# A change to a kernel

A Trainium2 kernel in raw Bass. Each change is traced through the code before it is run; then its result is given, and at the end why.

## The inputs

From the reference program:

~~~python
D_MODEL = 1024
BATCH = 1
SEQ = 2048
DEPTH = 1
HEAD_DIM = 64
RWKV_HEADS = 8
RWKV_WIDTH = RWKV_HEADS * HEAD_DIM
DECAY_LORA = 32
AAA_LORA = 32
ATTN_HEADS = 8
ATTN_WIDTH = ATTN_HEADS * HEAD_DIM
MIX_WIDTH = RWKV_WIDTH + ATTN_WIDTH
Q_RANK = 256
KV_RANK = 128
IDX_HEADS = 4
IDX_DIM = 64
TOPK_MAX = 256
Q_BLOCK = 128
NORM_EPS = 1e-6
LN_EPS = 1e-5
GN_EPS = 64e-5
SHIFT_SIZES = [RWKV_WIDTH, RWKV_WIDTH, RWKV_WIDTH, DECAY_LORA, AAA_LORA]
SHIFT_COLS = sum(SHIFT_SIZES)
IN_SIZES = [SHIFT_COLS, RWKV_WIDTH, Q_RANK, KV_RANK, IDX_DIM, IDX_HEADS, ATTN_WIDTH]
IN_COLS = sum(IN_SIZES)
SHIFT_SPLITS = np.cumsum(SHIFT_SIZES)[:-1].tolist()
IN_SPLITS = np.cumsum(IN_SIZES)[:-1].tolist()
N_MIXERS = 2
N_MEM = 256
MIX_WIDTH_2 = D_MODEL
MEM_HEADS = 4
MEM_WIDTH = MIX_WIDTH_2 // 4
MEM_HEAD_DIM = MEM_WIDTH // MEM_HEADS
MAIN_WIDTH = MIX_WIDTH_2 - MEM_WIDTH
MLA_HEADS = 12
QK_NOPE = 64
QK_ROPE = 32
V_HEAD = MAIN_WIDTH // MLA_HEADS
Q_LORA = (3 * D_MODEL) // 8
def setup_inputs(seed=0):
    out = dict(first_inputs(seed))
    for name, value in second_inputs(seed + 1).items():
        if name != "x":
            out[name + "_2"] = value
    return out
def setup_inputs(seed=0):
    import zlib
    import numpy as np
    out = dict(_drawn_inputs(seed))
    spreads = {}
    factors = {'k_k': 8.0,
     'gn_g': 2.846,
     'gn_b': 7.29,
     'q_norm_g': 6.982,
     'kv_norm_g': 8.0,
     'kidx_g': 7.654,
     'kidx_b': 8.0,
     'norm_g_l0_2': 8.0,
     'q_norm_g_l0_2': 8.0,
     'kv_norm_g_l0_2': 8.0,
     'mem_norm_g_l0_2': 8.0,
     'final_norm_g_2': 2.791}
    for name, (base, spread) in spreads.items():
        noise = np.random.default_rng([zlib.crc32(name.encode()), seed]).standard_normal(out[name].shape)
        drawn = base * np.exp(spread * noise) if base else spread * noise
        out[name] = __import__('jax').numpy.asarray(drawn.astype(out[name].dtype))
    for name, factor in factors.items():
        out[name] = (out[name] * factor).astype(out[name].dtype)
    return out
~~~

## The kernel

This version passes the check below. Parts that the changes do not touch are left out, as marked.

~~~python
import math
from contextlib import ExitStack
import numpy as np
import concourse.bass as bass
from concourse import mybir
F32 = mybir.dt.float32
FR = mybir.dt.float32r
BF16 = mybir.dt.bfloat16
I32 = mybir.dt.int32
ALU = mybir.AluOpType
ACT = mybir.ActivationFunctionType
AX = mybir.AxisListType.X
T = 2048
D = 1024
NT = T // 128
# ... lines 16 to 19 left out
N_EARLY = 4
# ... lines 21 to 33 left out
class Book:
# ... lines 35 to 39 left out
    def close(self):
        self.open = None
# ... lines 42 to 46 left out
        self.name, self.sem, self.by, self.at, self.book = name, sem, by, {}, book
    def up(self, *key):
        if not self.sem.known:
            assert key not in self.at, (self.name, key)
            self.sem.count += self.by
            self.at[key] = self.sem.count
            self.book.note("up", (id(self), key))
        return self.sem.handle, self.by
# ... lines 55 to 58 left out
    def then_inc(self, sem, by):
        return self
def each(ap):
    return math.prod(ap.shape[1:])
class Desk:
# ... lines 64 to 70 left out
    def wait_ge(self, signal, *key):
        if any(isinstance(k, int) and k < 0 for k in key):
            return
        if self.e is None:
            self.book.note("wait", (id(signal), key))
            return
        value = signal.at[key]
        if self.past.get(signal.sem, 0) < value:
            self.past[signal.sem] = value
            self.e.wait_ge(signal.sem.handle, value)
# ... lines 81 to 91 left out
    def dma(self, out, src):
        return self.e.dma_start(out, src) if self.e else self.idle(0.1, "dma")
    def mm(self, out, a, b, start=True, stop=True):
        if not self.e:
            part = (2 if a.shape[0] <= 64 else 1) * (2 if each(a) <= 64 else 1)
            return self.idle(0.00048 * each(b) / (2 if a.shape[0] <= 64 else 1) if a.dtype == FR else 0.03 + 0.0019 * max(64, each(b)) / part)
        return self.e.matmul(out, a, b, start=start, stop=stop, skip_group_check=True)
    def turn(self, out, src, ident):
        return self.e.transpose(out, src, ident) if self.e else self.idle(0.17)
    def act(self, out, src, f, bias=0.0, scale=1.0, acc=None):
        if not self.e:
            table = {ACT.Sqrt: "root", ACT.Exp: "exp", ACT.Tanh: "exp"}.get(f)
            return self.idle(0.1 + 0.00098 * each(out) + (0.19 if acc is not None else 0.0), table)
        if acc is None:
            return self.e.activation(out, src, f, bias=bias, scale=scale)
        return self.e.activation(out, src, f, bias=bias, scale=scale, accum_out=acc)
    def tt(self, out, a, b, op):
        return self.e.tensor_tensor(out, a, b, op) if self.e else self.vector(out)
    def ts(self, out, a, s1, s2, op0, op1=None):
        if not self.e:
            return self.vector(out)
        if op1 is None:
            return self.e.tensor_scalar(out, a, s1, None, op0)
        return self.e.tensor_scalar(out, a, s1, s2, op0, op1)
    def stt(self, out, a, s, b, op0, op1):
        if not self.e:
            return self.vector(out)
        return self.e.scalar_tensor_tensor(out=out, in0=a, scalar=s, in1=b, op0=op0, op1=op1)
# ... lines 120 to 123 left out
    def recip(self, out, a):
        return self.e.reciprocal(out, a) if self.e else self.vector(out, 0.15, 0.0063)
    def reduce(self, out, a, op, negate=False):
        return self.e.tensor_reduce(out, a, AX, op, negate=negate) if self.e else self.vector(a)
# ... lines 128 to 140 left out
class Order:
# ... lines 142 to 144 left out
    def bank(self, k, n=0):
# ... lines 146 to 154 left out
    def settle(self):
        place = {k: n for n, k in enumerate(self.pieces)}
        made = {x[1] for parts in self.books.values() for _, items in parts for x in items if x[0] == "up"}
        lanes = {}
        for engine, parts in self.books.items():
# ... lines 160 to 165 left out
        free, table, at = {e: 0.0 for e in lanes}, {e: "exp" for e in lanes}, {}
# ... lines 167 to 171 left out
        while any(lanes[e] for e in lanes):
# ... lines 173 to 196 left out
            last = t
            for y in items:
                if y[0] == "claim":
                    some = sorted((empty(n), n) for n in range(len(used)) if empty(n) is not None)[:len(y[1])]
# ... lines 201 to 205 left out
            for y in items:
                if y[0] == "op":
# ... lines 208 to 211 left out
                    last = t + (7.0 if y[2] == "dma" else 0.2)
# ... lines 213 to 218 left out
def spread(ap, n):
    return ap.unsqueeze(2).broadcast_to([ap.shape[0], ap.shape[1], n])
# ... lines 221 to 225 left out
def program(nc, A):
    ctx = ExitStack()
    with ctx:
# ... lines 229 to 246 left out
        big = ctx.enter_context(nc.psum_tensor("psum", [128, 4096], F32))
        bank = [big[:, 512 * i:512 * i + 512] for i in range(8)]
        scratch = {}
        for name, shape in (("q", [768, T]), ("sg", [512, T]), ("gaT", [512, T]), ("bon", [512, T]), ("ckvT", [128, T]), ("kidx", [128, T]),
# ... lines 251 to 253 left out
            scratch[name] = nc.dram_tensor("scr_" + name, shape, F32, kind="Internal").ap()
        for name, rows in (("hT", D), ("c2", 640), ("qn", 768), ("qr", 384), ("kn", 768)):
            for part in ("h", "l"):
                scratch[name + part] = nc.dram_tensor(f"scr_{name}{part}", [rows, T], F32, kind="Internal").ap()
        for name, rows in (("krr", 64), ("qm", 256), ("cos", 128), ("sin", 128)):
            scratch[name] = nc.dram_tensor("scr_" + name, [rows, T], F32, kind="Internal").ap()
        scratch["keys"] = nc.dram_tensor("scr_keys", [16, 128, 2, 512], F32, kind="Internal").ap()
        scratch["bias"] = nc.dram_tensor("scr_bias", [N_EARLY, 128, 1024], BF16, kind="Internal").ap()
        scratch["mrow"] = nc.dram_tensor("scr_mrow", [48, 4, 128], F32, kind="Internal").ap()
        def feat(name):
            return scratch[name].rearrange("(k p) t -> p k t", p=128)
# ... lines 265 to 276 left out
        class Stack:
            def __init__(self):
                self.c = ExitStack()
            def sb(self, name, shape, dt=F32):
                return self.c.enter_context(nc.sbuf_tensor(name, shape, dt))
            def two(self, name, shape, dt=F32, n=2):
                return [self.sb(f"{name}{i}", shape, dt) for i in range(n)]
# ... lines 284 to 297 left out
        SA = Stack()
# ... lines 299 to 304 left out
        under = Stack()
# ... lines 306 to 308 left out
        raw = SA.two("raw", [128, 4, 512])
# ... lines 310 to 356 left out
        def weave(weight, *lists):
            marked = []
            for n, x in enumerate(lists):
                at, all_ = 0.0, sum(weight(k) for k in x)
# ... lines 361 to 557 left out
        early.bank = lambda k, e: bank[4 + e]
# ... lines 559 to 666 left out
        def before(k, n=1):
# ... lines 668 to 767 left out
        def pe_a(q):
            q.wait_ge(d_cst)
            for k in q.pieces(turns_a):
# ... lines 771 to 786 left out
                elif what in ("half", "p"):
# ... lines 788 to 791 left out
                    h, wh, wl = xc[c % 2], wah[s % 4], wal[s % 4]
# ... lines 793 to 854 left out
        def act_a(q):
# ... lines 856 to 859 left out
            for k in q.pieces(turns_a):
# ... lines 861 to 925 left out
                elif what == "sum":
# ... lines 927 to 931 left out
                    q.act(rs[:, :], bank[small[k][0]], ACT.Sqrt, bias=eps[:, n // 2:n // 2 + 1],
                          scale=(1.0 / 256, 1.0 / 128, 1.0 / 64)[n]).then_inc(*a_act.up("sqrt", c, n))
# ... lines 934 to 1214 left out
        sb, two = P2.sb, P2.two
# ... lines 1216 to 1253 left out
        bias = two("bias", [128, T], BF16, n=3)
# ... lines 1255 to 1260 left out
        mx = two("mx", [128, 8], n=4)
# ... lines 1262 to 1376 left out
        late.bank = turns_2.bank
# ... lines 1378 to 1471 left out
        def pe_2(q):
            for k in q.pieces(turns_2):
# ... lines 1474 to 1580 left out
                elif what in ("gn0", "gn1", "gn2"):
                    i = k[1]
                    last = {"gn0": "yc", "gn1": "gv", "gn2": "yn"}[what]
# ... lines 1584 to 1662 left out
        def act_2(q):
            for k in q.pieces(turns_2):
# ... lines 1665 to 1697 left out
                elif what == "exp":
                    b, x = k[1:]
                    N = 128 * (nth(b) + 1)
                    for e in range(2):
                        p = Pb[pbuf(x, e)][:, 0:N]
                        q.wait_ge(t_dve, "max", b, x, e)
                        q.act(p, p, ACT.Exp, bias=mx[pbuf(x, e)][:, 4:5],
                              acc=sums(b)[:, 2 * x + e:2 * x + e + 1]).then_inc(*t_act.up("exp", b, x, e))
# ... lines 1706 to 1917 left out
        class Mix:
            def __init__(self, name, source, weight, resid, gain, top):
# ... lines 1920 to 1922 left out
                if top:
# ... lines 1924 to 1931 left out
                    later = two(f"{name}_r", [128, D])
# ... lines 1933 to 1945 left out
                    self.rest = sb(f"{name}_rest", [128, 512])
                    self.cs = two(f"{name}_cs", [128, 512])
# ... lines 1948 to 1958 stand in the diff
                    self.spare = two(f"{name}_s", [128, 2, 512], FR) + [sb(f"{name}_s2", [128, 2, 512])]
                    self.yh = two(f"{name}_yh", [128, 8, 128], FR)
                    self.yl = two(f"{name}_yl", [128, 8, 128], FR)
                    self.junk = sb(f"{name}_j", [128, D], BF16)
# ... lines 1963 to 1966 left out
                if top:
                    self.raw = [x[:, :] for x in self.o + self.g + self.x[1:3]]
                else:
                    self.raw = [x[:, :] for x in self.o[2:3] + self.g + early + self.o[0:1]]
                S.c.close()
                self.top = top
# ... lines 1973 to 1979 stand in the diff
                    order += [("half", last, 0), ("half", last, 1)]
# ... lines 1981 to 1987 stand in the diff
                        order += [("y", n), ("split", n), ("x", n)]
# ... lines 1989 to 2000 stand in the diff
                        if top:
                            order += [("second", n - 1), ("turn", n - 1, 0), ("turn", n - 1, 1), ("keep", n - 1)]
                    if top and n == 13:
# ... lines 2004 to 2012 stand in the diff
                return slice(128 * n, 128 * n + 128)
            def kept(self, i):
                if i < 4:
                    sl = slice(128 * i, 128 * i + 128)
                    return hc[0][:, 0, :, sl], hc[0][:, 1, :, sl]
                return self.hh[i % 2][:, :, :], self.hl[i % 2][:, :, :]
        def weight_upper(q, M, c):
            q.wait_ge(M.d_w[c], c)
# ... lines 2021 to 2027 stand in the diff
                q.wait_ge(e_dve, "y", 2 * i + 1)
            q.wait_ge(M.pe, "mm", i - 2, 1)
            q.act(M.yh[i % 2][:, :, :], M.y[i % 3][:, :, :], ACT.Copy).then_inc(*M.act.up("yh", i))
        def y_lower(q, M, i):
            q.wait_ge(M.act, "yh", i)
# ... lines 2033 to 2038 stand in the diff
                    c = k[1]
                    if c == 6 and M.top:
# ... lines 2041 to 2055 stand in the diff
                    if i == 10 and M.top:
                        q.dma(raw_w[0][:, :, :], A["w_in2"][0]).then_inc(*d_w4[0].up(0))
                elif k[0] == "x":
                    i = k[1]
                    if M.top and i == 0:
                        continue
                    if M.top and i in (1, 2):
                        q.wait_ge(M.dve, "wl", 5 + i)
# ... lines 2064 to 2079 left out
                elif k[0] == "keep" and k[1] > 3:
# ... lines 2081 to 2084 left out
                    q.dma(feat("hTh")[:, :, sl], M.hh[i % 2].bitcast(F32)[:, :, :]).then_inc(*M.d_hh[i % 2].up(i))
                    q.wait_ge(M.dve, "hl", i, 1)
                    q.wait_ge(M.d_hl[i % 2], max(i - 2, 3) if i > 5 else -1)
                    q.dma(feat("hTl")[:, :, sl], M.hl[i % 2].bitcast(F32)[:, :, :]).then_inc(*M.d_hl[i % 2].up(i))
# ... lines 2089 to 2106 left out
                    q.wait_ge(M.d_cs[e], 3)
            for i in range(NT - 3, NT):
# ... lines 2109 to 2127 stand in the diff
                    i, n = k[1], k[2]
                    b = bank[2 * (i % 2) + n]
                    h, l = M.yh[i % 2], M.yl[i % 2]
                    sl = slice(512 * n, 512 * n + 512)
# ... lines 2132 to 2140 stand in the diff
                    t.then_inc(*M.pe.up("mm", i, n))
                elif k[0] == "turn":
# ... lines 2143 to 2153 left out
        def mix_act(q, M):
            q.dma(M.gf[:, :], M.gain).then_inc(*M.d_g.up())
            if M.top:
                q.dma(M.g2[:, :], A["g_row2"]).then_inc(*M.d_g2.up())
            if M.top:
                q.dma(M.raw[7], M.weight[7]).then_inc(*M.d_w[7].up(7))
            for k in q.pieces(M.order):
                if k[0] == "w":
# ... lines 2162 to 2167 stand in the diff
                    i = k[1]
                    q.wait_ge(M.dve, "o", i, 1)
                    q.wait_ge(M.act, "sq", i - 1)
                    q.act(M.junk[:, :], M.o[i % 3][:, :], ACT.Square, acc=M.ss[:, i:i + 1]).then_inc(*M.act.up("sq", i))
                elif k[0] == "second":
# ... lines 2173 to 2175 left out
                    q.act(M.hjunk[:, :], M.g[i % 3][:, :], ACT.Square, acc=M.hss[:, i:i + 1]).then_inc(*M.act.up("hsq", i))
                elif k[0] == "turn":
# ... lines 2178 to 2181 left out
                    q.act(M.kept(i)[0][:, 4 * j:4 * j + 4, :], quads(bank[4 + (2 * i + j) % 4]), ACT.Copy).then_inc(*M.act.up("hh", i, j))
                elif k[0] == "first4":
                    q.wait_ge(M.dve, "arg", 3, 1)
                    q.wait_ge(d_w4[0], 0)
                    q.act(w4h[0][:, :, :], raw_w[0][:, :, :], ACT.Copy).then_inc(*b_act.up("wh", 0))
# ... lines 2187 to 2191 left out
        def mix_dve(q, M):
            for k in q.pieces(M.order):
# ... lines 2194 to 2205 stand in the diff
                    i, n = k[1], k[2]
                    sl = slice(512 * n, 512 * n + 512)
# ... lines 2208 to 2246 left out
                elif k[0] == "angle" and k[3] == 1:
# ... lines 2248 to 2266 left out
                    q.stt(M.rest[:, :], M.turns[:, :], -c1, M.ang[:, :], ALU.mult, ALU.add).then_inc(*M.dve.up("rest1", c, f))
                    q.wait_ge(M.dve, "rest1", c, f)
                    q.stt(M.rest[:, :], M.turns[:, :], -c2, M.rest[:, :], ALU.mult, ALU.add).then_inc(*M.dve.up("rest2", c, f))
# ... lines 2270 to 2273 left out
                    q.ts(M.rest[:, :], M.rest[:, :], 3.1415925, -3.1415925, ALU.min, ALU.max).then_inc(*M.dve.up("arg", c, f))
        def mix_pool(q, M):
# ... lines 2276 to 2283 stand in the diff
                    q.ts(M.ss[:, NT + i:NT + i + 1], M.ss[:, i:i + 1], 1.0 / D, 1e-6, ALU.mult, ALU.add).then_inc(*M.pool.up("ms", i))
                    q.wait_ge(M.pool, "ms", i)
                    q.tt(M.ss[:, 2 * NT + i:2 * NT + i + 1], M.ss[:, NT + i:NT + i + 1], neghalf[:, 0:1],
                         ALU.pow).then_inc(*M.pool.up("rs", i))
                elif k[0] == "second":
# ... lines 2289 to 2329 left out
        for half_ in range(2):
# ... lines 2331 to 2343 left out
            at = order_4.index(("p", s0, 2 * half_ + 1))
# ... lines 2345 to 2409 left out
        def pe_4(q):
            for k in order_4:
                if k[0] == "p":
# ... lines 2413 to 2415 left out
                    h, wh, wl = hc[c % 3], w4h[s % 5], w4l[s % 5]
# ... lines 2417 to 2442 left out
        def act_4(q):
            for k in order_4:
# ... lines 2445 to 2486 left out
                elif k[0] == "sum":
# ... lines 2488 to 2492 left out
                    q.act(z4[:, :], bank[5 + n % 2], ACT.Sqrt, bias=half[:, 20:21],
                          scale=1.0 / (256 if g else 384)).then_inc(*b_act.up("sqrt", g, c))
# ... lines 2495 to 2550 left out
        vm = P6.sb("vm", [128, 2, 256])
        SH = Stack()
# ... lines 2553 to 2561 left out
        rot1 = SH.two("rot1", [128, 512])
        rot2 = SH.two("rot2", [128, 512])
        eh = SH.two("eh", [128, 512], FR, n=5)
        wqh = SH.sb("wqh", [128, 12, 3, 128], FR)
        wql = SH.sb("wql", [128, 12, 3, 128], FR)
# ... lines 2567 to 2572 stand in the diff
        d_sel = landing("sel")
        SH.c.close()
        P6.c.close()
        H0.c.close()
# ... lines 2577 to 2598 left out
        after = order_h.index(("qr", 3, 1))
# ... lines 2600 to 2650 left out
        def sp_heads(q):
            for k in q.pieces(turns_h):
# ... lines 2653 to 2667 left out
                elif k[0] in ("qn", "qr2", "kn"):
# ... lines 2669 to 2671 left out
                    rows = slice(128 * t, 128 * t + 128)
# ... lines 2673 to 2876 left out
        def pool_heads(q):
            for k in q.pieces(turns_h):
# ... lines 2879 to 2882 left out
                q.ts(mss[:, 2 + i:3 + i], mss[:, i:i + 1], 1.0 / D, 1e-6, ALU.mult, ALU.add).then_inc(*m_pool.up("ms", i))
                q.wait_ge(m_pool, "ms", i)
                q.tt(mss[:, 4 + i:5 + i], mss[:, 2 + i:3 + i], neghalf[:, 0:1], ALU.pow).then_inc(*m_pool.up("rs", i))
        S5 = Stack()
# ... lines 2887 to 2892 left out
        for x, some in (("KNh", KNh), ("KNl", KNl), ("QNl", QNl), ("QRl", QRl), ("QNh", QNh), ("QNl", QNl), ("QRh", QRh), ("QRl", QRl)):
# ... lines 2894 to 2896 left out
        all5 = [S5.two(f"all{i}", [128, 2, 512]) for i in range(2)]
        rc5 = S5.sb("rc5", [128, 4, 128])
        Pm = S5.two("Pm", [128, 512])
        PTm = S5.two("PTm", [128, 4, 128])
        mx5 = S5.two("mx5", [128, 8], n=4)
# ... lines 2902 to 2907 stand in the diff
        msc = 0.125
        d_knh, d_knl, d_qnh, d_qnl, d_qrh, d_qrl = (landings("knh", 2), landings("knl", 2), landings("qnh", 3), landings("qnl", 3),
                                                    landings("qrh", 3), landings("qrl", 3))
        d_gat, d_y5, d_qm, d_gam = landings("gat", 2), landings("y5", 2), landings("qm", 2), landings("gam", 2)
        d_neg, d_mrow = landings("neg", 2), landings("mrow", 4)
        q_pe, q_act, q_dve, q_pool = signal("q_pe"), signal("q_act"), signal("q_dve"), signal("q_pool")
        e_pe, e_act, e_dve = signal("e_pe"), signal("e_act"), signal("e_dve")
        NUN = 24
        NST = 8 * NUN
# ... lines 2917 to 2920 left out
        order_5 = [("gat", 0), ("load", 1)]
        passes = passes[16:]
        for g in range(NST + 8):
# ... lines 2924 to 2934 left out
            order_5 += with_row(now[:many - 1])
            if 1 < g < NST + 2:
# ... lines 2937 to 2945 stand in the diff
                if r == 1:
                    order_5.append(("fold", u - 1))
                order_5.append(("acc", g - 2))
            if u and r == 2:
                order_5 += [("half", u - 1, 0), ("half", u - 1, 1)]
# ... lines 2951 to 2985 left out
        def zero_row(q, i, a):
            ps = slice(64 * a + 32, 64 * a + 64)
            rows, ones = QRl[i][ps, :].rearrange("p (n t) -> p n t", n=8), rep(one[ps, :], 8)
# ... lines 2989 to 2993 left out
        mix2 = Mix("m2", "y2T", A["w_out2"], scratch["x1"], A["final_g2"], False)
        qmh.append(mix2.spare[0])
        qml.append(mix2.spare[1])
        gam.append(mix2.spare[2])
        done = order_5.index(("acc", NST - 1)) + 1
        end_5 = order_5[done:]
        assert [k[0] for k in end_5] == ["half"] * 2 + ["sum"] + ["rc"] * 4 + ["out"]
# ... lines 3001 to 3012 stand in the diff
            for w in range(2):
                q.dma(scratch["y2T"][64 * h:64 * h + 64, columns(u, w)].rearrange("p (a t) -> p a t", a=4),
                      y5[u % 2][64 * w:64 * w + 64, :, :]).then_inc(*d_y5[u % 2].up(u, w))
        def load_memory(q, m):
            sl = slice(512 * m, 512 * m + 512)
# ... lines 3018 to 3024 stand in the diff
        def sum_pe(q, u):
            q.wait_ge(q_dve, "y0", u)
# ... lines 3027 to 3029 left out
            t.then_inc(*q_pe.up("sum", u))
        def end_dve(q, k):
            u = k[1]
            if k[0] == "rc":
                x = k[2]
                q.wait_ge(q_pe, "sum", u)
                if x == 0:
                    q.wait_ge(q_dve, "y", u - 1)
                q.recip(rc5[:, x, :], bank[6 + u % 2][:, 128 * x:128 * x + 128]).then_inc(*q_dve.up("rc", u, x))
            else:
                q.wait_ge(q_dve, "rc", u, 3)
                q.tt(y5[u % 2][:, :, :], y5[u % 2][:, :, :], rc5[:, :, :], ALU.mult).then_inc(*q_dve.up("y", u))
        def weight_after_heads(q, c):
            p = NST // 2 - 1 if c > 3 else NST // 2 - 2
            q.wait_ge(q_pe, "pv", p, 1)
            q.wait_ge(q_pool, "add", 2 * p + 1)
            weight_lower(q, mix2, c)
        def half_pool(q, u, w):
            a = all5[u % 2][w]
# ... lines 3049 to 3055 stand in the diff
            m, ts_ = i // 4, slice(128 * (i % 4), 128 * (i % 4) + 128)
# ... lines 3057 to 3063 stand in the diff
                        ps = slice(64 * e, 64 * e + 64)
                        t = q.mm(bank[4 + e][:, 0:256], Q[m % 2][ps, j, ts_], K[ps, j, :], x == 0, x == 2)
                t.then_inc(*e_pe.up("s", n))
            elif k[0] == "m2":
                q.wait_ge(e_dve, "p", n)
                if n == 0:
                    q.wait_ge(q_dve, "rc", NUN - 2, 3)
                q.wait_ge(e_act, "x", n - 1)
                for a in range(4):
                    t = q.turn(bank[6][:, 128 * a:128 * a + 128], Pm[n % 2][:, 128 * a:128 * a + 128], ident)
# ... lines 3074 to 3083 stand in the diff
                        t = q.mm(value_bank(n)[64 * e:64 * e + 64, 0:128], vm[:, a, 128 * j + 64 * e:128 * j + 64 * e + 64],
                                 PTm[n % 2][:, 2 * e + a, :], a == 0, a == 1)
                t.then_inc(*e_pe.up("v", n))
        def memory_act(q, k):
            if k[0] == "mq":
# ... lines 3089 to 3104 stand in the diff
                q.wait_ge(e_pe, "v", n - 2)
                q.act(PTm[n % 2][:, :, :], quads(bank[6]), ACT.Copy).then_inc(*e_act.up("x", n))
        def memory_dve(q, k):
# ... lines 3108 to 3132 stand in the diff
                q.wait_ge(d_gam[m % 2], m)
                if n == 0:
                    q.wait_ge(q_pe, "pv", NST // 2 - 1, 1)
                q.wait_ge(mix2.dve, "yl", i - 3)
                q.stt(mix2.y[i % 3][:, 6 + j, :], value_bank(n)[:, 0:128], 0.5, gam[m % 2][:, j, ts_], ALU.mult,
                      ALU.mult).then_inc(*e_dve.up("y", n))
        def sp_5(q):
            for k in order_5:
                if k[0] == "load":
                    load_heads(q, k[1], "l" if k[1] == 1 else "hl")
                elif k[0] == "gat":
                    u = k[1]
                    if u == NUN - 1:
# ... lines 3146 to 3156 left out
                    store_heads(q, k[1])
                elif k[0] == "early":
# ... lines 3159 to 3164 stand in the diff
        def max_at(n):
            return (4, 6)[n % 2] if n < 16 else 4
        def max_nope(q, v, b, x):
# ... lines 3168 to 3172 left out
            if n == 0:
                q.wait_ge(h_dve, "krl", 3)
                q.wait_ge(m_act, "vm", 1)
# ... lines 3176 to 3188 left out
        def pe_5(q):
            for k in order_5:
# ... lines 3191 to 3222 left out
                elif what == "pv":
# ... lines 3224 to 3228 left out
                    q.wait_ge(q_act, "exp", 2 * p + 1, 1)
# ... lines 3230 to 3232 left out
                            t = q.mm(bank[6 + u % 2][64 * w:64 * w + 64, :], V[c // 8][:, c % 8, 64 * h:64 * h + 64], PT[(2 * p + w) % 4][:, a, :],
                                     j == 0 and a == 0, j == 3 and a == 3)
# ... lines 3235 to 3241 stand in the diff
                if k[0] == "s":
                    g = k[1]
                    q.wait_ge(q_pe, "pv", g // 2 - 2, 1)
# ... lines 3245 to 3247 left out
                    for e in range(2):
                        q.wait_ge(q_pe, "s", g, e)
                        q.act(PT[g % 4][:, 2 * e:2 * e + 2, :], big[:, 1024 * e:1024 * e + 1024].rearrange("p (a b) -> p a b", a=2), ACT.Exp,
# ... lines 3251 to 3256 stand in the diff
            q.wait_ge(q_pe, "max", v, b, x)
            q.wait_ge(q_dve, "neg", v - 2)
            at = 512 * max_at(num_max[(v, b, x)])
            q.reduce(m8[v % 2][:, 2 * b + x:2 * b + x + 1], big[:, at:at + 1024], ALU.max, True).then_inc(*q_dve.up("max", v, b, x))
            if (b, x) == (3, 1):
# ... lines 3262 to 3264 left out
                q.tt(negm[v % 2][:, :], m[:, :, 0], m[:, :, 1], ALU.min).then_inc(*q_dve.up("neg", v))
        def dve_5(q):
            for k in order_5:
# ... lines 3268 to 3270 left out
                elif what == "acc":
                    g = k[1]
                    u, w = g // 8, g % 2
                    if g % 8 > 1:
                        q.wait_ge(q_pool, "add", g)
                        if g % 8 > 3:
                            q.wait_ge(q_dve, "acc", g - 2)
                        q.tt(all5[u % 2][w][:, :, :], all5[u % 2][w][:, :, :], part5[w][:, :, :], ALU.add).then_inc(*q_dve.up("acc", g))
                elif what == "fold":
                    u = k[1]
                    q.wait_ge(q_pe, "pv", 4 * u + 3, 1)
                    q.wait_ge(d_gat[u % 2], u, 1)
                    q.wait_ge(d_y5[u % 2], u - 2, 1)
# ... lines 3284 to 3291 stand in the diff
            for i in (1, 2):
                for a in range(2):
                    zero_row(q, i, a).then_inc(*q_pool.up("zero", i, a))
                    q.wait_ge(q_pool, "zero", i, a)
            for k in order_5:
                if k[0] == "s":
# ... lines 3298 to 3300 left out
                    q.wait_ge(q_act, "exp", g, 1)
                    if g == 2:
                        q.wait_ge(ended["sp"], 4)
                    if g % 8 < 2:
                        q.wait_ge(q_pe, "sum", u - 2)
                        q.tt(all5[u % 2][w][:, :, :], p[:, 0:2, :], p[:, 2:4, :], ALU.add).then_inc(*q_pool.up("add", g))
                    else:
                        if g % 8 > 3:
                            q.wait_ge(q_dve, "acc", g - 2)
                        elif u:
                            q.wait_ge(q_dve, "acc", 8 * u - 2 + w)
# ... lines 3312 to 3380 left out
def arrange(inp):
# ... lines 3382 to 3420 left out
    low = np.tile(np.stack([g["w_up"][0], g["a_up"][0]], axis=1), (3, 1, 1))
# ... lines 3422 to 3439 left out
def kernel(**inputs):
# ... lines 3441 to 3444 left out
    A = {k: nc.dram_tensor("in_" + k, a.shape, mybir.dt.from_np(a.dtype), kind="ExternalInput").ap()
         for k, a in arrays.items()}
    A["out"] = nc.dram_tensor("out_0", (T, D), F32, kind="ExternalOutput").ap()
# ... lines 3448 to 3450 left out
~~~

## The check

Each version is built for the chip and then run in the instruction-level simulator with its race detector on. The run must end, and the outputs must be finite and agree with the reference within bounds. A version can fail by a data race, a semaphore race, a deadlock, NaN or inf, wrong values, a read of memory that it has not written, or a refusal by the build. The simulator fills memory that was never written with NaN and refuses most reads of bytes that still belong to an earlier tile.

## Change 1, to the kernel above

~~~diff
--- before.py
+++ after.py
@@ -1948,11 +1948,16 @@
                     self.d_g2, self.d_pos, self.d_cs = landing(name + "g2"), landing(name + "pos"), landings(name + "cs", 2)
                     self.d_hh, self.d_hl = landings(name + "hh", 2), landings(name + "hl", 2)
                 else:
-                    self.y = two(f"{name}_y", [128, 8, 128], n=3)
+                    self.gf = sb(f"{name}_g", [128, D])
+                    later = two(f"{name}_y", [128, 8, 128])
                     self.x = two(f"{name}_r", [128, D], n=3)
+                    under = Stack()
+                    under.sb(f"{name}_past", [128, D])
+                    self.first_h = under.sb(f"{name}_fh", [128, 8, 128], FR)
+                    under.c.close()
                     self.o = two(f"{name}_o", [128, D], n=3)
                     self.g = two(f"{name}_q", [128, D], n=3)
-                    self.gf = sb(f"{name}_g", [128, D])
+                    self.y = [sb(f"{name}_y2", [128, 8, 128])] + later
                     under = Stack()
                     early = under.two(f"{name}_e", [128, D], n=3)
                     under.c.close()
@@ -1973,7 +1978,6 @@
                 self.d_g, self.d_w = landing(name + "g"), landings(name + "w", 8)
                 self.d_y, self.d_r, self.d_o = landings(name + "y", 3), landings(name + "r", 3), landings(name + "o", 3)
                 self.pe, self.act, self.dve, self.pool = [signal(f"{name}_{e}") for e in ("pe", "act", "dve", "pool")]
-                self.low = [self.pool if not top and c > 4 else self.dve for c in range(8)]
                 order = []
                 if not top:
                     last = 23
@@ -1981,7 +1985,7 @@
                 def memory(t):
                     some = [("m3", t - 2)] if 1 < t < 2 * NT + 2 else []
                     some += [("m2", t - 1)] if 0 < t < 2 * NT + 1 else []
-                    some += [("m1", t)] if t < 2 * NT else []
+                    some += [("m1", t), ("p", t)] if t < 2 * NT else []
                     return some + ([("mq", (t + 5) // 8)] if t % 8 == 3 and t + 5 < 2 * NT else [])
                 for n in range(NT + 4):
                     if n < NT:
@@ -1989,12 +1993,13 @@
                     if top and n < 4:
                         order += [("w", 2 * n), ("w", 2 * n + 1)]
                     if n == 0 and not top:
-                        order += [("m3", 0)] + memory(3) + [("w", c) for c in range(3, 8)]
+                        order += [("m1", 2), ("p", 2), ("w", 4), ("mm0", 0), ("m2", 2), ("m1", 3), ("p", 3), ("w", 5), ("mm0", 1), ("mq", 1)]
+                        order += memory(4) + [("w", 6), ("w", 7), ("mm0", 2)] + memory(5) + [("mm0", 3)]
                     if n < NT:
                         for x in range(2):
-                            order += ([] if top else memory(2 * n + x + 4)) + [("mm", n, x)]
-                            if not top and (n, x) == (0, 0):
-                                order += [("sum", last)] + [("rc", last, z) for z in range(4)] + [("out", last)]
+                            order += ([] if top or n == 0 else memory(2 * n + x + 4)) + [("mm", n, x)]
+                        if n == 0 and not top:
+                            order += [("sum", last)] + [("rc", last, z) for z in range(4)] + [("out", last)]
                         order.append(("norm", n))
                     if 0 < n <= NT:
                         order += [("store", n - 1)]
@@ -2004,9 +2009,9 @@
                         order += [("first4",)]
                     if top and 4 <= n < 12:
                         order += [("angle", (n - 4) // 2, (n - 4) % 2, x) for x in range(3)]
-                lanes = {"y": "y", "x": "x", "split": "split", "w": "w", "mm": "mm", "norm": "norm", "store": "store", "second": "second",
+                lanes = {"y": "y", "x": "x", "split": "split", "w": "w", "mm": "mm", "mm0": "mm", "norm": "norm", "store": "store", "second": "second",
                          "turn": "turn", "keep": "store", "first4": "first4", "half": "end", "sum": "end", "rc": "end", "out": "end",
-                         "mq": "mq", "m1": "m1", "m2": "m2", "m3": "m3"}
+                         "mq": "mq", "m1": "m1", "m2": "m2", "m3": "m3", "p": "p"}
                 self.order = Order(order, lambda k: lanes.get(k[0], "angle"), as_listed=() if top else ("pe",))
             def rows_of(self, i):
                 n = (i + 4) % NT if self.top else i
@@ -2021,7 +2026,7 @@
             q.act(M.wh[:, c, :], M.raw[c], ACT.Copy).then_inc(*M.act.up("wh", c))
         def weight_lower(q, M, c):
             q.wait_ge(M.act, "wh", c)
-            q.tt(M.wl[:, c, :], M.raw[c], M.wh[:, c, :].bitcast(F32), ALU.subtract).then_inc(*M.low[c].up("wl", c))
+            q.tt(M.wl[:, c, :], M.raw[c], M.wh[:, c, :].bitcast(F32), ALU.subtract).then_inc(*M.dve.up("wl", c))
         def y_upper(q, M, i):
             q.wait_ge(M.d_y[i % 3], i)
             if not M.top:
@@ -2033,6 +2038,20 @@
             q.wait_ge(M.pe, "mm", i - 2, 1)
             q.tt(M.yl[i % 2][:, :, :], M.y[i % 3][:, :, :], M.yh[i % 2].bitcast(F32)[:, :, :],
                  ALU.subtract).then_inc(*M.dve.up("yl", i))
+        def first_parts(M):
+            return (M.yh[0], M.yl[0]) if M.top else (M.first_h, first_l)
+        def rows_upper(q, j):
+            at = slice(6, 8) if j else slice(0, 6)
+            if j:
+                q.wait_ge(e_dve, "y", 1)
+            else:
+                q.wait_ge(mix2.d_y[0], 0)
+            q.act(mix2.first_h[:, at, :], mix2.y[0][:, at, :], ACT.Copy).then_inc(*mix2.act.up("rows", j))
+        def rows_lower(q, j):
+            at = slice(6, 8) if j else slice(0, 6)
+            q.wait_ge(mix2.act, "rows", j)
+            t = q.tt(first_l[:, at, :], mix2.y[0][:, at, :], mix2.first_h.bitcast(F32)[:, at, :], ALU.subtract)
+            t.then_inc(*(mix2.dve.up("yl", 0) if j else mix2.dve.up("rows")))
         def mix_sp(q, M):
             for k in q.pieces(M.order):
                 if k[0] == "w":
@@ -2041,15 +2060,12 @@
                         q.dma(M.raw[c], M.weight[c]).then_inc(*M.d_w[c].up(c))
                 elif k[0] == "y":
                     i = k[1]
-                    if M.top and i < 3:
+                    if M.top and i < 3 or i == 0:
                         continue
                     q.wait_ge(M.dve, "yl", i - 3)
                     if M.top:
                         q.dma(M.y[i % 3][:, :, :], feat(M.source)[:, :, M.rows_of(i)]).then_inc(*M.d_y[i % 3].up(i))
                     else:
-                        if i == 0:
-                            q.wait_ge(d_y5[0], NUN - 2, 1)
-                            q.wait_ge(d_y5[1], NUN - 3, 1)
                         if i == NT // 2:
                             q.wait_ge(d_y5[1], NUN - 1, 1)
                         q.dma(M.y[i % 3][:, 0:6, :], feat(M.source)[:, 0:6, M.rows_of(i)]).then_inc(*M.d_y[i % 3].up(i))
@@ -2109,19 +2125,21 @@
                 q.wait_ge(M.d_o[i % 3], i)
         def mix_pe(q, M):
             for k in q.pieces(M.order):
-                if k[0] == "mm" and k[1] == 0:
-                    x = k[2]
-                    h, l = M.yh[0], M.yl[0]
-                    q.wait_ge(M.dve, "yl", 0)
-                    for c in range(4 * x, 4 * x + 4):
-                        q.wait_ge(M.low[c], "wl", c)
+                if k[0] == "mm0" or M.top and k == ("mm", 0, 0):
+                    h, l = first_parts(M)
+                    if M.top or k[1] == 3:
+                        q.wait_ge(M.dve, "yl", 0)
+                    else:
+                        q.wait_ge(mix2.dve, "rows")
+                    for c in range(8) if M.top else range(2 * k[1], 2 * k[1] + 2):
+                        q.wait_ge(M.dve, "wl", c)
                         last = []
                         for n in range(2):
                             sl = slice(512 * n, 512 * n + 512)
                             q.mm(bank[n], h[:, c, :], M.wh[:, c, sl], c == 0, False)
                             q.mm(bank[n], h[:, c, :], M.wl[:, c, sl], False, False)
                             last.append(q.mm(bank[n], l[:, c, :], M.wh[:, c, sl], False, c == 7))
-                    if x:
+                    if M.top or k[1] == 3:
                         for n in range(2):
                             last[n].then_inc(*M.pe.up("mm", 0, n))
                 elif k[0] == "mm" and k[1]:
@@ -2132,9 +2150,11 @@
                     q.wait_ge(M.dve, "yl", i)
                     q.wait_ge(M.dve, "o", i - 2, n)
                     if not M.top and i == 1:
-                        q.wait_ge(e_dve, "y", 3 - 2 * n)
+                        q.wait_ge(e_dve, "y", 3 - n)
+                    if not M.top and (i, n) == (2, 1):
+                        q.wait_ge(e_dve, "y", 5)
                     for c in range(8):
-                        q.wait_ge(M.low[c], "wl", c)
+                        q.wait_ge(M.dve, "wl", c)
                         q.mm(b, h[:, c, :], M.wh[:, c, sl], c == 0, False)
                         q.mm(b, h[:, c, :], M.wl[:, c, sl], False, False)
                         t = q.mm(b, l[:, c, :], M.wh[:, c, sl], False, c == 7)
@@ -2162,6 +2182,8 @@
                     weight_upper(q, M, k[1])
                 elif k[0] in ("mq", "m1", "m2"):
                     memory_act(q, k)
+                elif k == ("split", 0) and not M.top:
+                    rows_upper(q, 1)
                 elif k[0] == "split":
                     y_upper(q, M, k[1])
                 elif k[0] == "norm":
@@ -2194,12 +2216,14 @@
                 if k[0] == "w":
                     if M.top:
                         weight_lower(q, M, k[1])
-                    elif k[1] < 5:
+                    else:
                         weight_after_heads(q, k[1])
-                elif k[0] in ("mq", "m1", "m2", "m3"):
+                elif k[0] in ("mq", "m1", "p", "m3"):
                     memory_dve(q, k)
                 elif k[0] in ("rc", "out"):
                     end_dve(q, k)
+                elif k == ("split", 0) and not M.top:
+                    rows_lower(q, 1)
                 elif k[0] == "split":
                     y_lower(q, M, k[1])
                 elif k[0] == "mm":
@@ -2276,8 +2300,6 @@
             for k in q.pieces(M.order):
                 if k[0] == "half":
                     half_pool(q, *k[1:])
-                elif k[0] == "w" and not M.top and k[1] > 4:
-                    weight_after_heads(q, k[1])
                 elif k[0] == "norm":
                     i = k[1]
                     q.wait_ge(M.act, "sq", i)
@@ -2567,6 +2589,7 @@
         el = SH.two("el", [128, 512], FR, n=5)
         mss = SH.sb("mss", [128, 6])
         sel = SH.sb("sel", [64, 128])
+        SH.sb("past_lower", [128, 896])
         m8 = SH.two("m8", [128, 8])
         negm = SH.two("negm", [128, 4], FR)
         kml = SH.sb("kml", [128, 2, 256], FR)
@@ -2902,6 +2925,7 @@
         qmh = [S5.sb("qmh0", [128, 2, 512], FR)]
         qml = [S5.sb("qml0", [128, 2, 512], FR)]
         gam = [S5.sb("gam0", [128, 2, 512])]
+        first_l = S5.sb("first_l", [128, 8, 128], FR)
         S5.c.close()
         P5.c.close()
         sc = 1.0 / math.sqrt(96.0)
@@ -2937,9 +2961,11 @@
                 order_5.append(("pv", g // 2 - 1, g % 2))
             if u and r == 3:
                 order_5.append(("sum", u - 1))
-            if u and r > 3:
+            if u and u < NUN - 1 and r > 3 or u == NUN and r > 3:
                 order_5.append(("rc", u - 1, r - 4))
-            if u and r == 7:
+            if u == NUN - 1 and r in (4, 5):
+                order_5 += [("rc", u - 1, 2 * r - 8), ("rc", u - 1, 2 * r - 7)]
+            if u and r == (5 if u == NUN - 1 else 7):
                 order_5.append(("out", u - 1))
             order_5 += with_row(now[many - 1:])
             if 1 < g < NST + 2:
@@ -3001,12 +3027,12 @@
         order_5 = order_5[:done]
         order_5.insert(order_5.index(("s", 8 * NUN - 6)), ("early",))
         order_5.insert(order_5.index(("s", NST - 6)) + 1, ("mq", 0))
-        for k, some in ((("s", NST - 3), [("m1", 0)]), (("s", NST - 2), [("m1", 1)]), (("out", NUN - 2), [("m2", 0)]),
-                        (("pv", NST // 2 - 1, 0), [("m2", 1), ("m1", 2)])):
+        for k, some in ((("s", NST - 3), [("m1", 0)]), (("acc", NST - 5), [("p", 0)]), (("s", NST - 2), [("m2", 0), ("m1", 1)]),
+                        (("acc", NST - 4), [("p", 1)]), (("s", NST - 1), [("m2", 1)])):
             at = order_5.index(k) + 1
             order_5[at:at] = some
-        at = order_5.index(("fold", NUN - 1))
-        order_5[at:at] = [("w", c) for c in range(3)]
+        at = order_5.index(("pv", NST // 2 - 1, 1))
+        order_5[at:at + 1] = [("rows",)] + [("w", c) for c in range(4)] + [order_5[at], ("m3", 0), ("m3", 1)]
         def store_heads(q, u):
             h = u // 2
             q.wait_ge(q_dve, "y", u)
@@ -3018,7 +3044,7 @@
             q.wait_ge(e_pe, "s", 8 * (m - 1) - 1)
             if m == 1:
                 for c in range(4, 7):
-                    q.wait_ge(mix2.low[c], "wl", c)
+                    q.wait_ge(mix2.dve, "wl", c)
             q.dma(qml[m % 2].bitcast(F32)[:, :, :], feat("qm")[:, :, sl]).then_inc(*d_qm[m % 2].up(m))
             q.wait_ge(e_dve, "y", 8 * (m - 1) - 1)
             q.dma(gam[m % 2][:, :, :], feat("gT")[:, 6:8, sl]).then_inc(*d_gam[m % 2].up(m))
@@ -3049,7 +3075,7 @@
             q.wait_ge(q_dve, "acc", 8 * u + 6 + w)
             q.tt(a[:, 0, :], a[:, 0, :], a[:, 1, :], ALU.add).then_inc(*q_pool.up("half", u, w))
         def value_bank(n):
-            return bank[3 - n // 2] if n < 4 else bank[7]
+            return bank[3 - n % 2] if n < 4 else bank[1] if n < 6 else bank[7]
         def memory_pe(q, k):
             n = k[1]
             i, j = divmod(n, 2)
@@ -3057,7 +3083,7 @@
             if k[0] == "m1":
                 if n == 0:
                     q.wait_ge(q_dve, "max", *seq_max[-1])
-                q.wait_ge(e_act, "exp", n - 1)
+                q.wait_ge(e_dve, "p", n - 1)
                 q.wait_ge(e_dve, "qml", m)
                 for x, (Q, K) in enumerate(((qmh, kmh), (qmh, kml), (qml, kmh))):
                     for e in range(2):
@@ -3074,10 +3100,13 @@
                 t.then_inc(*e_pe.up("t", n))
             else:
                 q.wait_ge(e_act, "x", n)
-                q.wait_ge(e_dve, "y", n - 1)
+                if n != 1:
+                    q.wait_ge(e_dve, "y", n - 1)
                 if n == 0:
                     q.wait_ge(q_act, "exp", NST - 1, 1)
                 if n == 4:
+                    q.wait_ge(mix2.dve, "o", 0, 1)
+                if n == 6:
                     q.wait_ge(q_dve, "rc", NUN - 1, 3)
                 for a in range(2):
                     for e in range(2):
@@ -3089,16 +3118,14 @@
                 m = k[1]
                 q.wait_ge(d_qm[m % 2], m)
                 q.wait_ge(e_pe, "s", 8 * (m - 1) - 1)
-                q.act(qmh[m % 2][:, :, :], qml[m % 2].bitcast(F32)[:, :, :], ACT.Copy).then_inc(*e_act.up("qmh", m))
+                q.act(qmh[m % 2][:, :, :], qml[m % 2].bitcast(F32)[:, :, :], ACT.Copy, scale=msc).then_inc(*e_act.up("qmh", m))
                 return
             n = k[1]
             if k[0] == "m1":
-                p, mx = Pm[n % 2], mx5[n % 4]
+                mx = mx5[n % 4]
                 q.wait_ge(e_dve, "neg", n)
-                q.wait_ge(e_pe, "t", n - 2)
                 for e in range(2):
-                    t = q.act(p[:, 256 * e:256 * e + 256], bank[4 + e][:, 0:256], ACT.Exp, bias=mx[:, 2 + e:3 + e], scale=msc,
-                              acc=mx[:, 4 + e:5 + e])
+                    t = q.act(bank[4 + e][:, 0:256], bank[4 + e][:, 0:256], ACT.Exp, bias=mx[:, e:e + 1], acc=mx[:, 2 + e:3 + e])
                 t.then_inc(*e_act.up("exp", n))
             else:
                 q.wait_ge(e_pe, "t", n)
@@ -3108,25 +3135,25 @@
             if k[0] == "mq":
                 m = k[1]
                 q.wait_ge(e_act, "qmh", m)
-                q.tt(qml[m % 2][:, :, :], qml[m % 2].bitcast(F32)[:, :, :], qmh[m % 2].bitcast(F32)[:, :, :],
-                     ALU.subtract).then_inc(*e_dve.up("qml", m))
+                q.stt(qml[m % 2][:, :, :], qml[m % 2].bitcast(F32)[:, :, :], msc, qmh[m % 2].bitcast(F32)[:, :, :],
+                      ALU.mult, ALU.subtract).then_inc(*e_dve.up("qml", m))
                 return
             n = k[1]
             i, j = divmod(n, 2)
             p, mx = Pm[n % 2], mx5[n % 4]
+            pair = big[:, 2048:3072].rearrange("p (a b) -> p a b", a=2)[:, :, 0:256]
             if k[0] == "m1":
                 q.wait_ge(e_pe, "s", n)
                 q.wait_ge(e_dve, "p", n - 4)
-                q.reduce(mx[:, 0:2], big[:, 2048:3072].rearrange("p (a b) -> p a b", a=2)[:, :, 0:256], ALU.max).then_inc(*e_dve.up("m", n))
-                q.wait_ge(e_dve, "m", n)
-                q.ts(mx[:, 2:4], mx[:, 0:2], -msc, None, ALU.mult).then_inc(*e_dve.up("neg", n))
+                q.reduce(mx[:, 0:2], pair, ALU.max, True).then_inc(*e_dve.up("neg", n))
+            elif k[0] == "p":
+                q.wait_ge(e_act, "exp", n)
+                q.wait_ge(e_pe, "t", n - 2)
+                q.recip(mx[:, 4:6], mx[:, 2:4]).then_inc(*e_dve.up("r", n))
+                q.wait_ge(e_dve, "r", n)
+                q.tt(p.rearrange("p (a b) -> p a b", a=2), pair, spread(mx[:, 4:6], 256), ALU.mult).then_inc(*e_dve.up("p", n))
             elif k[0] == "m2":
-                q.wait_ge(e_act, "exp", n)
-                q.recip(mx[:, 6:8], mx[:, 4:6]).then_inc(*e_dve.up("r", n))
-                q.wait_ge(e_dve, "r", n)
-                for e in range(2):
-                    t = q.ts(p[:, 256 * e:256 * e + 256], p[:, 256 * e:256 * e + 256], mx[:, 6 + e:7 + e], None, ALU.mult)
-                t.then_inc(*e_dve.up("p", n))
+                return
             else:
                 m, ts_ = i // 4, slice(128 * (i % 4), 128 * (i % 4) + 128)
                 q.wait_ge(e_pe, "v", n)
@@ -3159,6 +3186,9 @@
                     q.wait_ge(q_pe, "s", NST - 9, 1)
                     for c in range(7):
                         q.dma(mix2.raw[c], mix2.weight[c]).then_inc(*mix2.d_w[c].up(c))
+            q.wait_ge(d_y5[0], NUN - 2, 1)
+            q.wait_ge(d_y5[1], NUN - 3, 1)
+            q.dma(mix2.y[0][:, 0:6, :], feat("y2T")[:, 0:6, 0:128]).then_inc(*mix2.d_y[0].up(0))
             q.wait_ge(q_pe, "s", NST - 1, 1)
             q.dma(mix2.raw[7], mix2.weight[7]).then_inc(*mix2.d_w[7].up(7))
             q.wait_ge(q_pe, "pv", NST // 2 - 1, 1)
@@ -3235,7 +3265,7 @@
                     t.then_inc(*q_pe.up("pv", p, x))
                 elif what == "sum":
                     sum_pe(q, k[1])
-                elif what in ("m1", "m2"):
+                elif what in ("m1", "m2", "m3"):
                     memory_pe(q, k)
         def act_5(q):
             for k in order_5:
@@ -3251,6 +3281,8 @@
                               scale=sc).then_inc(*q_act.up("exp", g, e))
                 elif k[0] in ("mq", "m1", "m2"):
                     memory_act(q, k)
+                elif k[0] == "rows":
+                    rows_upper(q, 0)
                 elif k[0] == "w":
                     weight_upper(q, mix2, k[1])
         def max_dve(q, v, b, x):
@@ -3284,8 +3316,10 @@
                     q.stt(y5[u % 2][:, :, :], quads(bank[6 + u % 2]), 0.5, gat[u % 2][:, :, :], ALU.mult, ALU.mult).then_inc(*q_dve.up("y0", u))
                 elif what in ("rc", "out"):
                     end_dve(q, k)
-                elif what in ("mq", "m1", "m2"):
+                elif what in ("mq", "m1", "p", "m3"):
                     memory_dve(q, k)
+                elif what == "rows":
+                    rows_lower(q, 0)
                 elif what == "w":
                     weight_after_heads(q, k[1])
         def pool_5(q):
~~~

### Trace

1. The diff, hunk by hunk.
 - Mix (not top): `gf` moves first; `later` (two y buffers), `x`, `o`, `g`, then `m2_y2` become `y[0]`; an overlay places `first_h` (FR, 4 KiB) after a 4 KiB pad from the start of `o`.
 - `low` is removed, so every "wl" is on `M.dve`.
 - Order: new "p" and "mm0" pieces; "mm",0,x stays for DVE.
 - `rows_upper`/`rows_lower` fill `first_h`/`first_l` in two parts (blocks 0:6 and 6:8).
 - `mix_sp`: y load 0 moves to the end of `sp_5`.
 - `mix_pe`: the mm0 body; new waits on e_dve "y" 3-n and 5.
 - `past_lower` pad [128,896] in SH; `first_l` in S5.
 - order_5: rc/out of unit NUN-2 come earlier; memory pieces, rows, w 0..3, m3 0 and 1 are inserted.
 - `value_bank`: n=0,2 give bank 3; n=1,3 give bank 2; n=4,5 give bank 1; then 7.
 - Memory attention: qmh scaled by 0.125, exp written in place in banks 4/5, normalised by DVE into `Pm`.

2. Sets of the memory softmax. qmh = FR(0.125*q); qml = 0.125*q - qmh by `stt` (mult, subtract). The score is then scaled. `reduce(..., ALU.max, True)` gives the negated max in mx[:,0:2]; exp uses `bias=mx[:, e:e+1]` at scale 1 and acc in mx 2:4. The reciprocal lands in 4:6 and Pm = pair * recip. The arithmetic agrees with the old one. `p.rearrange("p (a b) -> p a b")` is taken on `Pm[n % 2]`, a tensor handle; `part`-style code calls `.bitcast` on handles, and handles offer rearrange as `tensor.rearrange`. Each operand is legal: one PSUM tensor input (`pair`), the other in SBUF. ScalarE reads and writes PSUM in fp32.

3. Banks 4/5 ordering. PE m1 n waits e_dve "p" n-1, which follows exp n-1. ACT exp n waits "neg" n, which follows "s" n. DVE p n waits "exp" n. Pm[n%2] is rewritten after PE "t" n-2. mx[n%4]: reduce n waits "p" n-4, which itself follows exp n-4. This closes.

4. PE order for m1 against p in order_5: m1 0 after s NST-3, p 0 after acc NST-5, m2 0 then m1 1 after s NST-2. In `order_5`, with g counting, acc g-2 is emitted in trip g, so acc NST-5 is in trip NST-3, after s NST-3. acc NST-4 is in trip NST-2, and p 1 follows it; m1 1 stands after s NST-2, earlier. Then s NST-1, m2 1. PE m1 1 waits p 0, which is earlier in DVE order: no cycle. Is bank 4/5 still in use by the maxima? PE m1 0 waits "max" of seq_max[-1], and `max_at` gives bank 4 for n≥16; closed.

5. m2 turns use bank 6. m2 n=0 waits q_dve rc NUN-2,3. Unit NUN-2=22 is even and uses bank[6 + 22%2] = 6; unit 23 uses bank 7. rc of unit 22 now completes at r=5, i.e. g = 8*23+5 = 189 = NST-3. m2 0 sits after s NST-2 = 190, so rc is earlier in DVE order. m2 1 waits `e_act x 0`. x 0 is issued by ACT at m2 0: `q.wait_ge(e_pe, "v", n - 2)`, negative for 0 and 1. Fine. Bank 6 turn 1 waits x 0. PTm[0] written at x 0, PTm[1] at x 1, and x 2 waits v 0.

6. The m2 0 position on ACT: x 0 waits t 0, which waits p 0, which waits exp 0. ACT order: s 189, m1 0, s 190, m2 0, m1 1, s 191, m2 1. PE at trip 190 issues s 190, m2 0, m1 1. PE m2 0 waits p 0; DVE p 0 waits exp 0. DVE p 0 stands after acc 187, which waits pool add 187, closed by exp 187. No cycle. m1 1 on ACT waits neg 1 → s 1 → p 0: fine. s 191 on ACT waits PE s 191, later than m1 1. Fine.

7. m3 0 and m3 1 in order_5 come after pv(NST/2-1, 1). PE m3 0: waits exp NST-1,1, so banks 2 and 3 are free of score halves (banks 0..3 are score banks). Writes bank 3. m3 1 skips the wait on y 0 and writes bank 2. m3 2 writes bank 3 and waits y 1, which follows y 0 in DVE order on one semaphore. m3 3: bank 2, waits y 2. m3 4: bank 1, waits "o" 0,1. Bank 1 is the output of mm 0 (n=1), read by DVE as o 0,1. m3 5: bank 1, waits y 4. m3 6: bank 7, waits rc 23,3. m3 7 on follows.

8. Who else writes bank 1, 2, 3 afterwards? mm i n uses bank 2*(i%2)+n: i=1 uses banks 2, 3; i=2 uses 0, 1; i=3 uses 2, 3. For i=1, n=0 (bank 2) waits y 3, the last bank 2 value; n=1 (bank 3) waits y 2. `3 - n` fits. For (2,1), bank 1 waits y 5. Fits if m3 4, 5 precede mm 2 on PE.
 m3 trips: memory(t) gives m3 t-2, m2 t-1, m1 t, p t. At n=0: explicit m1 2, m2 2, m1 3; memory(4) gives m3 2, m2 3, m1 4; memory(5) gives m3 3, m2 4, m1 5. Then n=1: memory(6), m3 4, m2 5, m1 6, before mm 1,0; memory(7), m3 5, before mm 1,1. Good. m3 4 waits o 0,1, issued by DVE at mm 0,1, which precedes memory(6)'s pieces. With y 3 produced before mm 1: yes.

9. mm0 writes banks 0 and 1. First mm0 0 has no direct wait on exp NST-1. m3 0 on PE waited exp NST-1,1, earlier on PE. Banks 0/1 are read by exp (NST-1,0), ordered before on ACT. Closed. Between mm0 groups, m1/m2/m3 go to banks 4-6, 3, 2: different banks from 0/1, so the start flags do not collide.

10. Weights: mm0 k needs wl 2k, 2k+1: mm0 0 needs 0, 1. w 0..3 are in order_5, w 4, 5 before mm0 0 and mm0 1, w 6, 7 before mm0 2. mm0 3 needs yl 0 and wl 6, 7. yl 0 comes from `split` 0, and where is ("split",0)? `order += [("y", n), ("split", n), ("x", n)]` is for n<NT at lines 1987-1988, ahead of the n==0 block. rows_upper(1) waits e_dve y 1, which comes from m3 1 in order_5. Closed. Blocks 0:6 need d_y[0] 0, moved into sp_5.

11. The d_y[0] count: sp_5 loads only blocks 0:6 for i=0, one up; the "y" 0 trip is skipped. Its source y2T rows, u even w 0: units 22 and 21 are waited for on d_y5. `store_heads` for NUN-2 must precede this on SP; it stands in order_5 at out. Columns 0:128 belong to the early half, so unit 23 is unneeded, as the untouched i == NT//2 wait on unit 23 shows. Does d_y5[1] NUN-3 also cover it? Same waits as removed.

12. y[0] storage. It now comes after g instead of at the front, written while phase 5 is running: SP loads y[0][:,0:6] before waiting on "s" NST-1 and pv. Which tensors were there? Layout: gf 4 K, later 8 K, x 12 K, o 12 K, g 12 K, y2 4 K. Offset of y[0] is 48 K from the mix base. `raw` uses o[2], g, early (overlay after y2) and o[0]. early begins right after y[0]; formerly it began after gf, the same total. first_h is at o[1] (28 K+4 K), so not raw[7] (o[0]), and o[2] is raw[0]. Does o[1] get written early? o 1 by DVE at mm 1, after mm 0 reads first_h: PE mm 1 is later than mm0 3. Closed.

13. What phase 5 tensors lay under first_h (o[1])? y[0] now sits where g[2] used to end: old order put y 0..12, x 12..24, o 24..36, g 36..48, gf 48..52. New order: gf 0..4, later 4..12, x 12..24, o 24..36, g 36..48, y[0] 48..52. x, o, g are unmoved; y[0] takes the gf slot, and gf takes y[0]'s. gf is loaded by mix_act, after phase 5's ACT work. first_h at 28..32 K is written by `rows` on ACT, possibly before pv of the last pair on PE. If K or PT sat under 24..36 K, raw[7] in o[0] is held back until s NST-1, while raw[0] in o[2] only until s NST-9, suggesting tiles that the last scores read under o[0]. first_h in o[1] is written with waits only on d_y[0] 0.

14. Ordering on that place: ACT reaches `rows` after exp NST-1, which waits s NST-1,1 on PE. So anything read by scores is finished. V and PT readers (pv, pool add) would not be. The placement is in left-out lines; w's existing uses wait for pv NST/2-2 only for wl/wh. gf's old slot held until mix_act, yet y[0]'s load waits only for units' stores. The store of unit 22 is after q_dve y 22, in trip 189, so s 190 and s 191 scores may be unread when the y[0] load lands. The author places m2_y2's slot beside `early`, which is loaded after s NST-9; that region is free of last-unit tiles. The slot itself is not printed.

15. first_l: S5 sized last, so its own slot after gam0; `past_lower` pads SH so that P-level m8, negm, kml stay past it. Growth is 4 KiB in S5, and 3.5 KiB in SH. el and others end earlier; kml is read by memory. The pad suggests fitted placement. Written by DVE rows_lower, long after heads.

16. DVE order at the end: pv entry, then rows, w 0..3, pv, m3 0, m3 1, then fold. DVE w c for c≤3 waits pv p=NST/2-2=94 and pool add 189, both earlier. c>3 waits pv 95 and add 191, in the Mix order after pv. DVE m3 0: e_dve y 0 requires v 0, and `if n == 0: wait pv NST/2-1,1`; that pv precedes m3 0 on PE. It writes y[0][:,6], waits d_gam 0. acc 190, 191 come afterwards in DVE order, yet add 191 does not need them (it needs acc 189). wh c on ACT: rows first, then w; PE m3 0 needs only exp 191 and x 0. ACT x 1 waits t 1, waits p 1. No cycle.

17. y[0] block writes: DMA 0:6 and DVE 6,7 are disjoint. y[0]'s next load, i=3, waits yl 0; yl 0 follows rows up 1 through act rows 1 and lower 0 in DVE order. yh i=2 in y_upper waits mm 0,1; yh[0] first written at i=2 now. M.pe up mm 0 n is raised in order 0, 1 by mm0 3. The removed y_upper leaves act "yh" 0 unraised; readers of it are yl 0 only, also replaced.

18. The Order class: the lane "p" was added for DVE, and mm0 shares lane "mm" with PE as listed. On DVE, p n and m3 may be reordered, but waits on earlier e_dve ups need key order only; the desk sets counts after settling. For PE "v" 1 skipping y 0: y values on e_dve are one semaphore from one engine in issue order.

19. Riskiest are y[0]'s early load and first_h over unseen phase 5 storage; nothing printed shows a conflict, and the coordinated pads point to computed slots. All printed waits close, so the forecast is a pass with a residue on a race over reused bytes.

Verdict before the run: it passes the check (chance of passing: 66 in 100).

### Result

The version passed the check. It also gave the right result on a Trainium2 chip.

## Why change 1 passed

A near version failed with a data race:

~~~text
PsumBankConflict: PSUM bank conflict (core 0): DVE READ(psum) and the earlier PE WRITE(psum) both use PSUM bank 3, partitions 0-31, and nothing orders them: the earlier instruction is PE instruction #21949 and engine DVE is only synchronized with PE instructions through #21946.
Prior Instruction I-44316 :  PE Matmult out=[dt.float32@psum_set+1664:[[4096, 64], [1, 128]]] in=[dt.float32@PTm1_set+128:[[512, 128], [1, 128]], dt.float32@vm_set+384:[[512, 128], [1, 64]]] start_tensor_calc=False stop_tensor_calc=True tile_size=(128, 64) tile_position=(0, 0) 
[cut]
~~~

From that version to this one:

~~~diff
--- before.py
+++ after.py
@@ -2151,5 +2151,5 @@
                     q.wait_ge(M.dve, "o", i - 2, n)
                     if not M.top and i == 1:
-                        q.wait_ge(e_dve, "y", 3 - 2 * n)
+                        q.wait_ge(e_dve, "y", 3 - n)
                     if not M.top and (i, n) == (2, 1):
                         q.wait_ge(e_dve, "y", 5)
@@ -3076,5 +3076,5 @@
             q.tt(a[:, 0, :], a[:, 0, :], a[:, 1, :], ALU.add).then_inc(*q_pool.up("half", u, w))
         def value_bank(n):
-            return bank[3 - n // 2] if n < 6 else bank[7]
+            return bank[3 - n % 2] if n < 4 else bank[1] if n < 6 else bank[7]
         def memory_pe(q, k):
             n = k[1]
@@ -3101,5 +3101,6 @@
             else:
                 q.wait_ge(e_act, "x", n)
-                q.wait_ge(e_dve, "y", n - 2)
+                if n != 1:
+                    q.wait_ge(e_dve, "y", n - 1)
                 if n == 0:
                     q.wait_ge(q_act, "exp", NST - 1, 1)
@@ -3110,5 +3111,5 @@
                 for a in range(2):
                     for e in range(2):
-                        t = q.mm(value_bank(n)[64 * e:64 * e + 64, 128 * j:128 * j + 128], vm[:, a, 128 * j + 64 * e:128 * j + 64 * e + 64],
+                        t = q.mm(value_bank(n)[64 * e:64 * e + 64, 0:128], vm[:, a, 128 * j + 64 * e:128 * j + 64 * e + 64],
                                  PTm[n % 2][:, 2 * e + a, :], a == 0, a == 1)
                 t.then_inc(*e_pe.up("v", n))
@@ -3161,5 +3162,5 @@
                     q.wait_ge(q_pe, "pv", NST // 2 - 1, 1)
                 q.wait_ge(mix2.dve, "yl", i - 3)
-                q.stt(mix2.y[i % 3][:, 6 + j, :], value_bank(n)[:, 128 * j:128 * j + 128], 0.5, gam[m % 2][:, j, ts_], ALU.mult,
+                q.stt(mix2.y[i % 3][:, 6 + j, :], value_bank(n)[:, 0:128], 0.5, gam[m % 2][:, j, ts_], ALU.mult,
                       ALU.mult).then_inc(*e_dve.up("y", n))
         def sp_5(q):
~~~

The easiest place to break is the PSUM bank shared by consecutive value products. In the near version, `bank[3 - n // 2]` put n = 0 and n = 1 both in bank 3. `q.wait_ge(e_dve, "y", n - 2)` was skipped for n = 1, because -1 is negative.

The message names a matmul at `psum_set+1664`, which is 1536 + 128, so bank 3, column 128. It reads `PTm1_set+128`, so n is odd, and column 128 means j = 1. The DVE partner is not printed; likely it is the `stt` for y 0 reading columns 0:128 of bank 3. The columns differ, but the bank and the quadrant are the same. The PSUM page of the Trainium skill states the rule: accesses by two engines must be ordered per bank and quadrant, not per address.

Here `bank[3 - n % 2]` puts n = 0 in bank 3 and n = 1 in bank 2, so n = 1 may skip the wait (n = 0 has no earlier value). Every n from 2 on waits for y n-1. Thus n = 2 reuses bank 3 after y 1, and n = 3 reuses bank 2 after y 2. The output matmuls then wait with `3 - n`: bank 2 for y 3, bank 3 for y 2. Bank 1 is guarded by `"o", 0, 1` before n = 4 and by y 5 before mm 2,1.

The trace in hindsight. The forecast was right. Steps 7 and 8 decided it: they followed every bank's reuse to a wait.

Step 14 is false in "only for wl/wh": `weight_upper` writes wh after waiting on `M.d_w[c]` alone, and only `weight_after_heads`, which writes wl, waits for `"pv"`.

Step 15 is false in "P-level m8, negm, kml": the code has `SH.two("m8"`, `SH.two("negm"` and `SH.sb("kml"`.

Step 16 is false in "acc 190, 191 come afterwards in DVE order". acc 190 is appended in trip 192, while pv 95,1, before which rows stands, belongs to trip 193. Only acc 191 comes afterwards.

Steps 12 to 15 rested on left-out lines: the phase 5 tiles beneath `y[0]` and `first_h` are not printed, and their placement was inferred from the pads. The pass reports no race or stale read there.

To carry over. When a change moves PSUM results between banks or relaxes a reuse wait, list which index lands in which bank and check that each skipped wait joins two indices in different banks; disjoint columns of one bank do not help.
